# A change to a kernel

A Trainium2 kernel in raw Bass. Each change is traced through the code before it is run; then its result is given, and at the end why.

## The inputs

From the reference program:

~~~python
D_MODEL = 1024
BATCH = 1
SEQ = 256
DEPTH = 2
GRID_W = 64
NORM_EPS = 1e-6
N_DIR = 2
RW_HEADS = 8
RW_HEAD_DIM = 64
RW_WIDTH = RW_HEADS * RW_HEAD_DIM
RW_DECAY_LORA = 64
RW_ICLR_LORA = 64
RW_GATE_LORA = 128
RW_LN_EPS = 64e-5
CV_GROUPS = 8
CV_WIDTH = CV_GROUPS * 64
CV_KSIZE = 3
AT_Q_HEADS = 8
AT_KV_HEADS = 2
AT_HEAD_DIM = 64
AT_Q_BLOCK = 128
ROPE_THETA = 10000.0
N_BRANCH = 3
BRANCH_WIDTH = 512
D_FF = 4 * D_MODEL
RW_COLS = 3 * RW_WIDTH + N_DIR * RW_DECAY_LORA + N_DIR * RW_ICLR_LORA + RW_GATE_LORA
CV_COLS = 3 * CV_WIDTH
AT_COLS = (AT_Q_HEADS + 2 * AT_KV_HEADS) * AT_HEAD_DIM
GATE_COLS = N_BRANCH * D_MODEL
IN_COLS = RW_COLS + CV_COLS + AT_COLS + GATE_COLS
kernel_name = "hybrid_rwkv7_conv_gqa_gated_encoder"
_drawn_inputs = setup_inputs
def setup_inputs(seed: int = 0) -> dict:
    key = jax.random.key(seed)
    ks = jax.random.split(key, 32)
    L, D = DEPTH, D_MODEL
    nrm = lambda k, shape, s: jax.random.normal(k, shape, jnp.float32) * s
    uni = lambda k, shape, lo, hi: jax.random.uniform(k, shape, jnp.float32, lo, hi)
    return {
        "x": nrm(ks[0], (BATCH, SEQ, D), 1.0),
        "norm1_g": 1.0 + nrm(ks[1], (L, D), 0.02),
        "w_in": nrm(ks[2], (L, D, IN_COLS), D ** -0.5),
        "rw_mu_prev": uni(ks[3], (L, RW_COLS), 0.0, 0.5),
        "rw_mu_next": uni(ks[4], (L, RW_COLS), 0.0, 0.5),
        "rw_w0": uni(ks[5], (L, N_DIR, RW_WIDTH), -6.0, 1.0),
        "rw_w2": nrm(ks[6], (L, N_DIR, RW_DECAY_LORA, RW_WIDTH), 0.1),
        "rw_a0": nrm(ks[7], (L, N_DIR, RW_WIDTH), 0.5),
        "rw_a2": nrm(ks[8], (L, N_DIR, RW_ICLR_LORA, RW_WIDTH), 0.1),
        "rw_g2": nrm(ks[9], (L, RW_GATE_LORA, RW_WIDTH), RW_GATE_LORA ** -0.5),
        "rw_k_k": 0.85 + nrm(ks[10], (L, RW_WIDTH), 0.05),
        "rw_k_a": 1.0 + nrm(ks[11], (L, RW_WIDTH), 0.05),
        "rw_r_k": nrm(ks[12], (L, RW_HEADS, RW_HEAD_DIM), 0.1),
        "rw_ln_g": 1.0 + nrm(ks[13], (L, RW_WIDTH), 0.02),
        "rw_ln_b": nrm(ks[14], (L, RW_WIDTH), 0.01),
        "cv_w": nrm(ks[15], (L, CV_KSIZE, CV_WIDTH), 0.5),
        "cv_b": nrm(ks[16], (L, CV_WIDTH), 0.01),
        "at_q_g": 1.0 + nrm(ks[17], (L, AT_HEAD_DIM), 0.02),
        "at_k_g": 1.0 + nrm(ks[18], (L, AT_HEAD_DIM), 0.02),
        "w_branch": nrm(ks[19], (L, N_BRANCH, BRANCH_WIDTH, D), BRANCH_WIDTH ** -0.5),
        "w_out": nrm(ks[20], (L, D, D), D ** -0.5),
        "norm2_g": 1.0 + nrm(ks[21], (L, D), 0.02),
        "w_mlp1": nrm(ks[22], (L, D, D_FF), D ** -0.5),
        "w_mlp2": nrm(ks[23], (L, D_FF, D), D_FF ** -0.5),
    }
def setup_inputs(seed=0):
    import zlib
    import numpy as np
    out = dict(_drawn_inputs(seed))
    spreads = {}
    factors = {'rw_w2': 3.395,
     'rw_k_k': 3.057,
     'rw_ln_g': 7.789,
     'rw_ln_b': 8.0,
     'cv_b': 8.0,
     'at_q_g': 8.0,
     'at_k_g': 8.0}
    for name, (base, spread) in spreads.items():
        noise = np.random.default_rng([zlib.crc32(name.encode()), seed]).standard_normal(out[name].shape)
        drawn = base * np.exp(spread * noise) if base else spread * noise
        out[name] = __import__('jax').numpy.asarray(drawn.astype(out[name].dtype))
    for name, factor in factors.items():
        out[name] = (out[name] * factor).astype(out[name].dtype)
    return out
~~~

## The kernel

This version passes the check below. Parts that the changes do not touch are left out, as marked.

~~~python
from contextlib import ExitStack
import numpy as np
import concourse.bass as bass
from concourse import mybir
F32 = mybir.dt.float32
F32R = mybir.dt.float32r
ALU = mybir.AluOpType
ACT = mybir.ActivationFunctionType
AX = mybir.AxisListType
P = 128
D = 1024
SEQ = 256
NT = SEQ // P
KT = D // P
DEPTH = 2
H = 8
HD = 64
RW = H * HD
JT = RW // P
C = 64
FF = 4 * D
EPS = 1e-6
# ... lines 23 to 25 left out
KV = 2
# ... lines 27 to 30 left out
U_AT = U_RW + 15
U_CV = (U_AT + 6, U_AT + 9, U_AT + 18, U_AT + 21)
U_GATE = (U_AT + 12, U_AT + 24, U_AT + 30, U_AT + 36)
# ... lines 34 to 40 left out
PARAMS = {}
_at = 0
for _name, _n in (("norm1_g", KT), ("norm2_g", KT), ("mu_prev", 15), ("mu_next", 15), ("w0", 8), ("a0", 8),
                  ("k_k", 4), ("k_a", 4), ("r_k", 4), ("ln_g", 4), ("ln_b", 4), ("cv_w", 12), ("cv_b", 4)):
# ... lines 45 to 52 stand in the diff
for _name, _n in (("ident", P), ("sel", P), ("rope_c", NT * HD), ("rope_s", NT * HD), ("reset", SEQ),
                  ("incl", 2 * 2 * P), ("first", 2 * P), ("level", 2 * 5 * C), ("headsum", 2)):
    CONST[_name] = _at
# ... lines 56 to 58 left out
    def __init__(self, sem, per, start=0):
        self.sem, self.per, self.start = sem, per, start
    def after(self, layer, n):
        return self.sem, layer * self.per + (self.start + n)
def build(nc, x_in, stream, params, lora, gains, consts, out):
    with ExitStack() as ctx:
        sem = lambda name: ctx.enter_context(nc.semaphore(name))
        sig = lambda name, per, start=0: Signal(sem(name), per, start)
        bank = [ctx.enter_context(nc.psum_tensor(f"bank{i}", [P, 512], F32)) for i in range(8)]
        place = [nc.sbuf_base + (-nc.sbuf_base) % 32]
        def sb(name, shape, dt=F32):
            size = 4 * int(np.prod(shape[1:]))
            t = nc.alloc_sbuf_tensor_at(name, shape, dt, offset=place[0])
            place[0] += size + (-size) % 32
            return t
# ... lines 74 to 77 left out
        h_hi = sb("h_hi", [P, KT, SEQ], F32R)
        h_lo = sb("h_lo", [P, KT, SEQ], F32R)
        y_at = place[0]
# ... lines 81 to 86 stand in the diff
        der = sb("der", [P, NDER])
        lor = sb("lor", [P, 3, RW])
        gain = sb("gain", [P, (H + KV) * HD])
# ... lines 90 to 95 left out
        ksum = sb("ksum", [P, JT, SEQ])
        v_tok = sb("v_tok", [P, NT, RW])
        a_t = sb("a_t", [P, JT, SEQ])
        lw = sb("lw", [P, JT, SEQ])
        cum = sb("cum", [P, JT, SEQ])
        e_cum = sb("e_cum", [P, JT, SEQ])
        kr = sb("kr", [P, JT, 2, SEQ])
        kh = sb("kh", [P, JT, SEQ])
        gates_at = place[0]
        bh = sb("bh", [P, JT, SEQ])
        kh_tok = sb("kh_tok", [P, NT, RW])
        bh_tok = sb("bh_tok", [P, NT, RW])
        bq = sb("bq", [P, H, 2, P])
        kq = sb("kq", [P, H, 2, P])
        xt = sb("xt", [P, H, P])
        state = sb("state", [P, JT, P])
        s_new = sb("s_new", [P, JT, HD])
        small = sb("small", [P, 4, 16])
        cc = sb("cc", [P, SEQ])
        cz = sb("cz", [P, SEQ + 2])
        kk = nc.alloc_sbuf_tensor_at("kk", [P, JT, SEQ], F32, offset=y_at)
        y_tok = nc.alloc_sbuf_tensor_at("y_tok", [P, NT, RW], F32, offset=y_at + 4 * JT * SEQ)
        assert place[0] <= nc.sbuf_usable_end, (place[0], nc.sbuf_usable_end)
        xm = a_t[:, :, :].rearrange("p j (e s) -> p (j e) s", e=2)
# ... lines 120 to 125 stand in the diff
        xn1 = z[:, 0:8, :].rearrange("p (t a) b -> p t (a b)", t=2)
        place[0] = overlay
        yb_hi = sb("yb_hi", [P, 2 * JT, SEQ], F32R)
# ... lines 129 to 133 left out
        q_sq = sb("q_sq", [P, NT, (H + KV) * HD])
        q_rt = sb("q_rt", [P, NT, (H + KV) * HD])
        rot = sb("rot", [P, NT, (H + KV) * HD])
# ... lines 137 to 143 stand in the diff
        p_t = sb("p_t", [P, 2, NT, SEQ])
        nmx = sb("nmx", [P, 8, NT])
# ... lines 146 to 164 left out
        def con(name, n, at=0, rows=P):
            return cst[0:rows, CONST[name] + at:CONST[name] + at + n]
        def par_of(name, i):
            return par[:, PARAMS[name] + i:PARAMS[name] + i + 1]
        ident = con("ident", P)
        ident_in = sem("ident_in")
        consts_in = sem("consts_in")
# ... lines 172 to 195 left out
        kksq_s = sig("kk_squared", 1)
        nrm_ps = sig("kk_norm_in_psum", 1)
        nrm_mx = sig("kk_norm_guarded", 1)
        nrm_rs = sig("kk_rnorm", 1)
        vt_ps = sig("v_tok_in_psum", 2)
        vt_s = sig("v_tok_ready", 2)
        rnt_ps = sig("rnorm_t_in_psum", 1)
        rnt_s = sig("rnorm_t_ready", 2)
        kkn_ps = sig("rnorm_spread_in_psum", 2)
# ... lines 205 to 210 stand in the diff
        khb_s = sig("khat_bhat_ready", 4)
        tok_ps = sig("hat_tok_in_psum", 8)
# ... lines 213 to 229 left out
        u_ps = sig("u_in_psum", 8)
# ... lines 231 to 240 left out
        bon_in = sig("bonus_in", 1)
# ... lines 242 to 252 left out
        cv_s = sig("cv_ready", 4)
        cvhi_s = sig("cv_hi_ready", 1)
# ... lines 255 to 260 stand in the diff
        qt_ps = sig("qt_in_psum", 3)
        qt_s = sig("qt_ready", 3)
# ... lines 263 to 296 left out
        def _(sp):
            sp.dma_start(x[:, :, :], x_in.rearrange("(t p) d -> p t d", p=P)).then_inc(x_loaded, 16)
            sp.dma_start(cst[:, 0:P], consts[:, 0:P]).then_inc(ident_in, 16)
            with sp.Fori(0, DEPTH) as l:
# ... lines 301 to 303 left out
                sp.dma_start(par[:, :], params[l]).then_inc(pars_in, 16)
                sp.dma_start(raw[:, 1, :], stream[l, 1]).then_inc(landed[1], 16)
                sp.dma_start(cst[:, P:], consts[:, P:]).then_inc(consts_in, 16)
# ... lines 307 to 318 left out
        def _(pool):
# ... lines 320 to 322 left out
            with pool.Fori(0, DEPTH) as l:
                def lo(u, it=0):
                    s, c, k = u % RING, (u // CHUNK) % 2, u % CHUNK
                    pool.wait_ge(*hi_ready.after(l, it * MLP_BODY + u + 1))
                    pool.tensor_tensor(w_lo[:, s, :], raw[:, c, k * UNIT:(k + 1) * UNIT],
                                       w_hi[:, s, :].bitcast(F32), ALU.subtract).then_inc(lo_ready.sem, 1)
                def rsqrt(o, i, n):
                    return pool.tensor_tensor(o, i, mhalf[:, 0:n], ALU.pow)
                pool.wait_ge(*meansq.after(l, 1))
                rsqrt(rstd[:, :], mean2[:, :], 2).then_inc(rstd_s.sem, 1)
                for u in range(U_AT + RING):
# ... lines 334 to 347 stand in the diff
                rsqrt(rstd[:, :], mean2[:, :], 2).then_inc(rstd_s.sem, 1)
                for u in range(U_MLP + RING, U_MLP + 2 + MLP_BODY):
                    lo(u)
                with pool.Fori(1, 5) as it:
                    for u in range(U_MLP + 2, U_MLP + 2 + MLP_BODY):
                        lo(u, it)
                for u in range(UNITS - 2, UNITS):
                    lo(u)
        @block.scalar
        def _(act):
            with act.Fori(0, DEPTH) as l:
                def split(u, it=0):
# ... lines 360 to 364 left out
                    act.activation(w_hi[:, s, :], raw[:, c, k * UNIT:(k + 1) * UNIT],
                                   ACT.Copy).then_inc(hi_ready.sem, 1)
                def norm(n, xn):
# ... lines 368 to 374 left out
                    act.activation(xn[:, 0, :], x[:, 0, :], ACT.Identity, scale=rstd[:, 0:1]).then_inc(xn_s.sem, 1)
# ... lines 376 to 379 left out
                    for k in range(KT):
                        act.wait_ge(*ht_ps.after(l, KT * n + k + 1))
                        act.activation(h_hi[:, k, :], ht_bank(n, k)[:, 0:SEQ], ACT.Identity,
                                       scale=par_of(f"norm{n + 1}_g", k)).then_inc(hhi_s.sem, 1)
# ... lines 384 to 387 left out
                def attention_inputs(a):
                    for t in range(NT):
                        act.wait_ge(*(unit_used.after(l, U_AT + 3 * a + 3) if t else at_ps.after(l, a + 1)))
                        act.activation(qkv[:, t, a * 384:(a + 1) * 384], bank[6 + t][:, 0:384],
                                       ACT.Copy).then_inc(at_s.sem, 1)
                def gate(i, k):
                    act.wait_ge(*unit_used.after(l, U_GATE[i] + k + 1))
                    act.activation(gth(i, k), bank[gate_bank(i, k)][:, 0:SEQ], ACT.Tanh,
                                   scale=0.5).then_inc(g3_s.sem, 1)
                def split3(u):
                    for k in range(3):
                        split(u + k)
                for u in range(U_AT):
                    act.wait_ge(*unit_used.after(l, u + 1))
                    act.activation(z[:, u, :], bank[u % 4][:, 0:SEQ], ACT.Identity,
                                   scale=der[:, D_MU + u:D_MU + u + 1]).then_inc(rw_sc.sem, 1)
                    split(u + RING)
                act.wait_ge(*rw_sh.after(l, 15))
                act.activation(z[:, 12, :], z[:, 12, :], ACT.Tanh).then_inc(lora_act.sem, 1)
                act.activation(z[:, 14, :], z[:, 14, :], ACT.Tanh, scale=0.5).then_inc(lora_act.sem, 1)
# ... lines 408 to 415 stand in the diff
                    for part, th in enumerate((lw, a_t)):
# ... lines 417 to 423 stand in the diff
                                act.wait_ge(*lora_ps.after(l, 4 * d + 2 * part + j // 2 + 1))
                            at = (D_W0, D_A0)[part] + JT * d + j
# ... lines 426 to 431 stand in the diff
                    act.wait_ge(*cum_s.after(l, d + 1))
                    act.activation(e_cum[:, :, :], cum[:, :, :], ACT.Exp).then_inc(exp_s.sem, 1)
                    act.activation(lw[:, :, :], lw[:, :, :], ACT.Exp).then_inc(exp_s.sem, 1)
                    act.activation(cum[:, :, :], cum[:, :, :], ACT.Exp, scale=-1.0).then_inc(exp_s.sem, 1)
# ... lines 436 to 438 left out
                    else:
                        attention_inputs(1)
                        split3(U_CV[1])
                    for i, (o, t) in enumerate(((kh_tok, 0), (kh_tok, 1), (bh_tok, 0), (bh_tok, 1))):
                        act.wait_ge(*tok_ps.after(l, 4 * d + i + 1))
                        act.activation(o[:, t, :], bank[4 + i][:, :], ACT.Copy).then_inc(tok_s.sem, 1)
                    if d:
                        split3(U_CV[2])
                        split3(U_CV[3])
                    for i, t in enumerate(tiles_of[d]):
                        g = 2 * d + i
                        for li in range(5):
                            for e in range(2):
                                act.wait_ge(*xt_ps.after(l, 10 * g + 2 * li + e + 1))
                                act.activation(xt[:, 4 * e:4 * e + 4, :].rearrange("p a b -> p (a b)"),
                                               bank[4 + e][:, :], ACT.Copy).then_inc(xt_s.sem, 1)
                        for ci, c in enumerate(tiles_of[d]):
                            n, q = 2 * g + ci, C * c
                            act.wait_ge(*r_ps.after(l, n + 1))
                            act.activation(r_b[q:q + C, :], bank[6][q:q + C, :], ACT.Copy).then_inc(r_s.sem, 1)
                            act.wait_ge(*u_ps.after(l, n + 1))
                            act.activation(u_b[q:q + C, :], bank[7][q:q + C, :], ACT.Copy,
# ... lines 461 to 468 stand in the diff
                            act.activation(y_tok[:, t, :], bank[0][:, :], ACT.Copy).then_inc(y0_s.sem, 1)
                        split3((U_GATE[0], U_GATE[0] + 3, U_GATE[1], U_GATE[1] + 3)[g])
                for k in range(6):
                    gate(1, k)
                    split(U_GATE[2] + k)
                act.wait_ge(*cv_s.after(l, JT))
                act.wait_ge(*bon_in.after(l, 1))
                act.activation(yb_hi[:, 0:JT, :], cv, ACT.Copy).then_inc(cvhi_s.sem, 1)
                for j in range(JT):
                    if j % 2 == 0:
                        act.wait_ge(*yt_ps.after(l, j // 2 + 1))
                    ins = act.activation(e_cum[:, j, :], bank[j // 2][:, (j % 2) * SEQ:(j % 2 + 1) * SEQ], ACT.Identity,
                                         scale=par_of("ln_g", j), bias=par_of("ln_b", j))
# ... lines 482 to 484 left out
                act.activation(y_hi[:, :, :], kh[:, :, :], ACT.Copy).then_inc(yhi_s.sem, 1)
# ... lines 486 to 491 left out
                for i in range(2):
                    act.wait_ge(*qt_ps.after(l, i + 1))
                    act.activation(q_t[:, 2 * i:2 * i + 2, :].rearrange("p a b -> p (a b)"), bank[4 + i][:, :],
                                   ACT.Copy, scale=HD ** -0.5).then_inc(qt_s.sem, 1)
                act.wait_ge(*qt_ps.after(l, 3))
                act.activation(k_t[:, :], bank[6][:, 0:SEQ], ACT.Copy).then_inc(qt_s.sem, 1)
                def exps(i):
# ... lines 499 to 502 left out
                    for t in range(NT):
                        ins = act.activation(prob[:, i % 2, t, :], bank[b][:, t * SEQ:(t + 1) * SEQ], ACT.Exp,
                                             bias=nmx[:, i, t:t + 1], accum_out=rsum[:, i, t:t + 1])
# ... lines 506 to 512 left out
                for i in range(H):
# ... lines 514 to 516 left out
                    act.activation(p_t[:, i % 2, :, :].rearrange("p a b -> p (a b)"), bank[4 + i % 2][:, :],
                                   ACT.Copy).then_inc(pt_s.sem, 1)
# ... lines 519 to 522 left out
                act.wait_ge(*o_ps.after(l, H))
                for b in range(2):
                    act.activation(yb_hi[:, JT + 2 * b:JT + 2 * b + 2, :].rearrange("p a b -> p (a b)"),
                                   bank[6 + b][:, :], ACT.Copy).then_inc(ohi_s.sem, 1)
                split(U_BRANCH + RING + 7)
                for i in range(4):
                    split(U_BRANCH + RING + 8 + i)
                    for k in range(2):
                        act.wait_ge(*mg_s.after(l, 2 * i + k + 1))
                        act.activation(m_hi[:, 2 * i + k, :], twice[:, 2 * i + k, :], ACT.Copy,
                                       scale=0.5).then_inc(mhi_s.sem, 1)
# ... lines 534 to 540 left out
                def round_u(p, it=0):
                    s = p % 3
                    act.wait_ge(*us_s.after(l, 3 * it + p + 1))
                    act.activation(u_hi[:, s, :, :].rearrange("p a b -> p (a b)"), usq[:, s, :],
                                   ACT.Copy).then_inc(uhi_s.sem, 1)
# ... lines 546 to 565 left out
        def _(dve):
            dve.wait_ge(x_loaded, 16)
            dve.sem_inc(x_new.sem, 3)
            with dve.Fori(0, DEPTH) as l:
                count = [0]
                def then(ins):
                    count[0] += 1
                    ins.then_inc(dve_step, 1)
                    dve.wait_ge(dve_step, count[0])
                def norm(n, xn):
                    dve.wait_ge(*sumsq.after(l, 2 * n + 2))
                    dve.tensor_scalar(mean2[:, :], stat[:, :], 1.0 / D, EPS, ALU.mult, ALU.add).then_inc(meansq.sem, 1)
# ... lines 578 to 581 left out
                    for k in range(KT):
                        dve.wait_ge(*hhi_s.after(l, KT * n + k + 1))
                        dve.scalar_tensor_tensor(h_lo[:, k, :], ht_bank(n, k)[:, 0:SEQ], par_of(f"norm{n + 1}_g", k),
                                                 h_hi[:, k, :].bitcast(F32), ALU.mult,
                                                 ALU.subtract).then_inc(hlo_s.sem, 1)
                def derive():
                    dve.wait_ge(pars_in, (l + 1) * 16)
                    mp, mn = (par[:, PARAMS[k]:PARAMS[k] + 15] for k in ("mu_prev", "mu_next"))
# ... lines 590 to 597 stand in the diff
                for u in range(U_AT):
                    ps = bank[u % 4]
                    dve.wait_ge(*rw_sc.after(l, u + 1))
                    then(dve.scalar_tensor_tensor(z[:, u, 1:SEQ], ps[:, 0:SEQ - 1], par_of("mu_prev", u),
                                                  z[:, u, 1:SEQ], ALU.mult, ALU.add))
                    dve.scalar_tensor_tensor(z[:, u, 0:SEQ - 1], ps[:, 1:SEQ], par_of("mu_next", u),
                                             z[:, u, 0:SEQ - 1], ALU.mult, ALU.add).then_inc(rw_sh.sem, 1)
                dve.wait_ge(*rw_sh.after(l, 15))
                def convolve(i):
                    tap = lambda k: par_of("cv_w", 4 * k + i)
                    dve.wait_ge(*cc_s.after(l, i + 1))
                    dve.wait_ge(*unit_used.after(l, U_CV[i] + 2))
                    dve.tensor_tensor(cz[:, 1:SEQ + 1], bank[3][:, 0:SEQ], cc[:, :], ALU.mult).then_inc(cx_s.sem, 1)
                    dve.wait_ge(*cx_s.after(l, i + 1))
                    then(dve.tensor_scalar(cv[:, i, :], cz[:, 0:SEQ], tap(0), par_of("cv_b", i), ALU.mult, ALU.add))
                    for k in (1, 2):
                        then(dve.scalar_tensor_tensor(cv[:, i, :], cz[:, k:SEQ + k], tap(k), cv[:, i, :],
                                                      ALU.mult, ALU.add))
                def centre(t):
                    y3 = y_tok[:, t, :].rearrange("p (h v) -> p h v", v=HD)
                    sq = kh[:, 2 * t:2 * t + 2, :].rearrange("p j (a v) -> p (j a) v", v=HD)
                    mean = small[:, 0, t * H:(t + 1) * H]
                    then(dve.tensor_reduce(mean, y3, AX.X, ALU.add))
                    then(dve.tensor_scalar(mean, mean, 1.0 / HD, None, ALU.mult))
                    then(dve.tensor_tensor(y3, y3, mean.unsqueeze(2).to_broadcast([P, H, HD]), ALU.subtract))
                    then(dve.tensor_tensor(sq, y3, y3, ALU.mult))
                    then(dve.tensor_reduce(small[:, 2, t * H:(t + 1) * H], sq, AX.X, ALU.add))
                dve.wait_ge(consts_in, (l + 1) * 16)
# ... lines 626 to 636 stand in the diff
                    dve.wait_ge(*lora_th.after(l, 2 * d + 1))
                    then(dve.tensor_scalar(lw[:, :, :], lw[:, :, :], -DECAY / 2, -DECAY / 2, ALU.mult, ALU.add))
                    for j in range(JT):
                        o, i = cum[:, j, :], lw[:, j, :]
                        if d:
                            o, i = o[:, ::-1], i[:, ::-1]
# ... lines 643 to 657 stand in the diff
                            dve.tensor_tensor(v, v, bank[4 + i][:, :], ALU.mult).then_inc(kk_s.sem, 1)
# ... lines 659 to 673 stand in the diff
                    for i, t in enumerate(tiles_of[d]):
                        g = 2 * d + i
                        if g:
                            dve.wait_ge(*y_ps.after(l, g))
                        for e in range(2):
                            v = xm[:, 4 * e:4 * e + 4, :]
                            dve.wait_ge(*a_ps.after(l, 2 * g + e + 1))
                            then(dve.tensor_tensor(v, bank[4 + e][:, :].rearrange("p (a b) -> p a b", a=4),
                                                   first_mask(d), ALU.mult))
                            dve.tensor_tensor(v, v, ident4, ALU.add).then_inc(x_up.sem, 1)
# ... lines 684 to 691 left out
                        for li in range(5):
# ... lines 693 to 700 left out
                            for e in range(2):
                                if li < 4:
# ... lines 703 to 705 left out
                                    dve.tensor_tensor(v, v, bank[2 + e][:, :], ALU.add).then_inc(x_up.sem, 1)
                                else:
                                    v = xt[:, 4 * e:4 * e + 4, :].rearrange("p a b -> p (a b)")
# ... lines 709 to 724 stand in the diff
                                continue
                            dve.wait_ge(*st_ps.after(l, updates(n) + 1))
                            for e in range(2):
                                r = slice(HD * e, HD * (e + 1))
                                ins = dve.tensor_tensor(s_new[r, :, :], state[r, :, HD * e:HD * (e + 1)],
                                                        bank[1][r, :].rearrange("p (a b) -> p a b", a=JT)[
                                                            :, :, HD * e:HD * (e + 1)],
                                                        ALU.add)
                            then(ins)
                            for e in range(2):
                                r = slice(HD * e, HD * (e + 1))
                                ins = dve.tensor_tensor(state[r, :, HD * e:HD * (e + 1)], s_new[r, :, :],
                                                        e_cum[r, :, last:last + 1].to_broadcast([HD, JT, HD]), ALU.mult)
                            ins.then_inc(st_s.sem, 1)
                            dve.wait_ge(*st_s.after(l, updates(n) + 1))
                        if d:
                            dve.wait_ge(*y_ps.after(l, g + 1))
                            dve.tensor_tensor(y_tok[:, t, :], y_tok[:, t, :], bank[0][:, :],
                                              ALU.add).then_inc(y1_s.sem, 1)
                        if g == 3:
                            dve.wait_ge(*y1_s.after(l, 2))
                            centre(t)
                            dve.tensor_scalar(small[:, 2, :], small[:, 2, :], 1.0 / HD, LN_EPS, ALU.mult,
                                              ALU.add).then_inc(gn_var.sem, 1)
                        dve.wait_ge(*unit_used.after(l, U_CV[g] + 3))
                        dve.tensor_tensor(cv[:, g, :], cv[:, g, :], bank[4][:, 0:SEQ], ALU.mult).then_inc(cv_s.sem, 1)
# ... lines 751 to 759 left out
                for i in range(2):
# ... lines 761 to 764 left out
                    then(dve.scalar_tensor_tensor(flat(e_cum), bank[4 + i][:, :], 0.5, flat(e_cum), ALU.mult, ALU.add))
                    dve.wait_ge(*g_ps.after(l, i + 1))
                    dve.tensor_tensor(flat(kh), flat(e_cum), bank[6 + i][:, :], ALU.mult).then_inc(yo_s.sem, 1)
                dve.wait_ge(*yhi_s.after(l, 1))
                dve.tensor_tensor(y_lo[:, :, :], kh[:, :, :], y_hi[:, :, :].bitcast(F32),
# ... lines 770 to 772 left out
                dve.tensor_tensor(yb_lo[:, 0:JT, :], cv, yb_hi[:, 0:JT, :].bitcast(F32),
                                  ALU.subtract).then_inc(cvlo_s.sem, 1)
# ... lines 775 to 786 stand in the diff
                    qn, q2, q3 = q_rt[:, t, :], q_sq[:, t, :], rot[:, t, :]
                    cos = con("rope_c", HD, t * HD).unsqueeze(1).to_broadcast([P, NH, HD])
                    sin = con("rope_s", HD, t * HD).rearrange("p (a b c) -> p a b c", a=2, b=2)
                    then(dve.tensor_tensor(heads(qn), heads(qkv[:, t, 0:NH * HD]),
                                           a_st[:, 1, t * NH:(t + 1) * NH].unsqueeze(2).to_broadcast([P, NH, HD]),
                                           ALU.mult))
                    then(dve.tensor_tensor(qn, qn, gain[:, :], ALU.mult))
                    dve.tensor_tensor(heads(q2), heads(qn), cos, ALU.mult)
                    for a in range(2):
                        for b in range(2):
                            pick = lambda v, b: v.rearrange("p (h a b c) -> p h a b c", a=2, b=2, c=16)[:, :, a, b, :]
                            ins = dve.tensor_tensor(pick(q3, b), pick(qn, 1 - b),
                                                    sin[:, a, b, :].unsqueeze(1).to_broadcast([P, NH, 16]), ALU.mult)
                    then(ins)
# ... lines 801 to 803 left out
                    dve.tensor_tensor(qn[:, H * HD:], q2[:, H * HD:], q3[:, H * HD:], ALU.add).then_inc(rope_s.sem, 1)
                def maxes(i):
                    b = i % 2
                    dve.wait_ge(*sc_ps.after(l, i + 1))
                    dve.tensor_reduce(nmx[:, i, :], bank[b][:, :].rearrange("p (t s) -> p t s", t=NT), AX.X, ALU.max,
                                      negate=True).then_inc(mx_s.sem, 1)
                def merge_two(i):
# ... lines 811 to 813 left out
                    for k in range(2):
                        flat = lambda v: v.rearrange("p a b -> p (a b)")
                        then(dve.scalar_tensor_tensor(flat(gmul[:, k, :, :]), flat(gates(i, 3 * k, 2)), 1.0,
                                                      bank[2 + k][:, :], ALU.add, ALU.mult))
                        dve.tensor_tensor(twice[:, 2 * i + k, :], gmul[:, k, 0, :], gmul[:, k, 1, :],
# ... lines 819 to 834 stand in the diff
                    dve.wait_ge(*ohi_s.after(l, b + 1))
                    dve.tensor_tensor(flat(yb_lo), bank[6 + b][:, :], flat(yb_hi).bitcast(F32),
# ... lines 837 to 839 left out
                for i in range(4):
                    dve.wait_ge(*unit_used.after(l, U_BRANCH + KT + i + 1))
                    for k in range(2):
                        then(dve.scalar_tensor_tensor(gmul[:, k, 0, :], gth(i, 3 * k + 2), 1.0,
                                                      bank[4 + i][:, k * SEQ:(k + 1) * SEQ], ALU.add, ALU.mult))
                        v = twice[:, 2 * i + k, :]
                        dve.tensor_tensor(v, v, gmul[:, k, 0, :], ALU.add).then_inc(mg_s.sem, 1)
# ... lines 847 to 851 left out
                def residual(n, last):
                    for t in range(NT):
# ... lines 854 to 857 left out
                        for n in range(2):
                            v = x[:, t, n * 512:(n + 1) * 512]
                            dve.tensor_tensor(v, v, bank[2 * t + n][:, :], ALU.add).then_inc(x_new.sem, 1)
# ... lines 861 to 881 left out
        def _(pe):
            pe.sem_inc(unit_used.sem, 1)
            pe.wait_ge(ident_in, 16)
            with pe.Fori(0, DEPTH) as l:
                def weights(u, it=0):
                    pe.wait_ge(*lo_ready.after(l, it * MLP_BODY + u + 1))
                def columns(o, s, tiles=KT, width=P, at=0, hi=h_hi, lo=h_lo, base=0, used=True,
                            arriving=None):
                    for k in range(tiles):
# ... lines 891 to 894 left out
                        pe.matmul(o, w_hi[:, s, c], lo[:, base + k, :], start=False, stop=False)
                        ins = pe.matmul(o, w_lo[:, s, c], hi[:, base + k, :], start=False, stop=(k == tiles - 1))
                    if used:
                        ins.then_inc(unit_used.sem, 1)
                def norm(n, xn):
                    for t, ready in enumerate((xn_s, xn1_s)):
                        pe.wait_ge(*ready.after(l, n + 1))
                        for k in range(KT):
                            ins = pe.transpose(ht_bank(n, k)[:, t * P:(t + 1) * P], xn[:, t, k * P:(k + 1) * P], ident)
# ... lines 904 to 906 left out
                for u in range(U_AT):
                    weights(u)
# ... lines 909 to 919 stand in the diff
                            c = slice(k * 384, (k + 1) * 384)
                            pe.matmul(o, h_hi[:, k, tok], hi[:, c], start=(k == 0), stop=False)
                            pe.matmul(o, h_hi[:, k, tok], lo[:, c], start=False, stop=False)
                            ins = pe.matmul(o, h_lo[:, k, tok], hi[:, c], start=False, stop=(k == KT - 1))
                        if t == 0:
                            ins.then_inc(at_ps.sem, 1)
                        else:
                            ins.then_inc(unit_used.sem, 3)
                def gate(i, k):
                    g = 6 * i + k
                    weights(U_GATE[i] + k)
# ... lines 931 to 934 left out
                    columns(bank[gate_bank(i, k)][:, 0:SEQ], (U_GATE[i] + k) % RING)
                def convolution_half(i, n):
                    u, k0 = U_CV[i] + n // 2, KT // 2 * (n % 2)
# ... lines 938 to 941 left out
                    for k in range(k0, k0 + KT // 2):
                        c = slice(k * P, (k + 1) * P)
                        pe.matmul(o, w_hi[:, s, c], h_hi[:, k, :], start=(k == 0), stop=False)
                        pe.matmul(o, w_hi[:, s, c], h_lo[:, k, :], start=False, stop=False)
# ... lines 946 to 966 stand in the diff
                            ins = pe.matmul(bank[2 * part + j // 2][:, (j % 2) * SEQ:(j % 2 + 1) * SEQ],
                                            lor[HD * d:HD * (d + 1), part, j * P:(j + 1) * P],
# ... lines 969 to 971 left out
                for d in range(2):
# ... lines 973 to 976 left out
                    else:
                        pe.wait_ge(*y0_s.after(l, 2))
                        pe.wait_ge(*st_s.after(l, updates(4)))
# ... lines 980 to 1000 stand in the diff
                    for i, src in enumerate((kh, bh)):
                        pe.wait_ge(*khb_s.after(l, 2 * d + i + 1))
                        if i == 0:
                            pe.wait_ge(*(g3_s.after(l, 6) if d else at_s.after(l, 4)))
                        for t in range(NT):
                            for j in range(JT):
                                ins = pe.transpose(bank[4 + 2 * i + t][:, j * P:(j + 1) * P],
                                                   src[:, j, t * P:(t + 1) * P], ident)
                            ins.then_inc(tok_ps.sem, 1)
                    for i, t in enumerate(tiles_of[d]):
# ... lines 1011 to 1013 left out
                        if i:
                            pe.wait_ge(*(y1_s.after(l, 1) if d else y0_s.after(l, 1)))
                            pe.wait_ge(*st_s.after(l, updates(2 * g)))
                            pe.wait_ge(*cv_s.after(l, g))
                        pe.wait_ge(*khb_s.after(l, 2 * d + 2))
# ... lines 1019 to 1071 left out
                        for ci, c in enumerate(tiles_of[d]):
# ... lines 1073 to 1094 left out
                            ins.then_inc(u_ps.sem, 1)
# ... lines 1096 to 1113 left out
                pe.wait_ge(*bon_in.after(l, 1))
# ... lines 1115 to 1135 left out
                pe.wait_ge(*cv_s.after(l, JT))
# ... lines 1137 to 1165 left out
                def branch(i, b):
                    hi, lo, base = ((y_hi, y_lo, 0), (yb_hi, yb_lo, 0), (yb_hi, yb_lo, JT))[b]
# ... lines 1168 to 1267 left out
        before = (i < j) if d == 0 else (i > j)
# ... lines 1269 to 1337 left out
~~~

## The check

Each version is built for the chip and then run in the instruction-level simulator with its race detector on. The run must end, and the outputs must be finite and agree with the reference within bounds. A version can fail by a data race, a semaphore race, a deadlock, NaN or inf, wrong values, a read of memory that it has not written, or a refusal by the build. The simulator fills memory that was never written with NaN and refuses most reads of bytes that still belong to an earlier tile. The race detector takes semaphore waits and drains, with what follows from them, as order. Queue order serves between TensorE's matmuls and transposes, except in the row-tile case below; on another engine it does not order a compute instruction's write after an earlier compute instruction's read, whatever the distance. It also counts as data races, when nothing orders them, two engines on one PSUM bank and 32-partition quadrant, reads included; two matmuls from different row tiles of one tiling mode into one bank and quadrant; and two Pool instructions in which different Q7 cores both read or both write the same 16 partitions, the cores being counted from each operand's start partition. A wait on an engine's compute instruction covers its earlier compute instructions. Most reads of SBUF or PSUM bytes last written under another tensor's name are refused, padding included.

## Change 1, to the kernel above

~~~diff
--- before.py
+++ after.py
@@ -45,8 +45,8 @@
     PARAMS[_name] = _at
     _at += _n
 NPAR = _at
-D_MU, D_W0, D_A0, D_KA = 0, 15, 23, 31
-NDER = 35
+D_MU, D_W0, D_A0, D_KA, D_KB = 0, 15, 23, 31, 35
+NDER = 39
 LEVELS = (1, 2, 4, 8, 16, 32)
 CONST = {}
 _at = 0
@@ -81,6 +81,7 @@
         y_hi = sb("y_hi", [P, JT, SEQ], F32R)
         y_lo = sb("y_lo", [P, JT, SEQ], F32R)
         qkv = sb("qkv", [P, NT, QKV])
+        a_st = sb("a_st", [P, 3, 20])
         gth0 = sb("gth0", [P, 6, SEQ])
         cst = sb("cst", [P, NCONST])
         par = sb("par", [P, NPAR])
@@ -120,6 +121,8 @@
         zm = cum[:, :, :].rearrange("p j (e s) -> p (j e) s", e=2)
         r_b = lw[:, 0:2, :].rearrange("p a b -> p (a b)")
         u_b = lw[:, 2:4, :].rearrange("p a b -> p (a b)")
+        kk_sq = e_cum
+        y_flat = y_tok[:, :, :].rearrange("p t c -> p (t c)")
         rn_t = kh[0:2, :, :].rearrange("p a b -> p (a b)")
         bonus_v = kq[:, 0:4, :, :].rearrange("p a b c -> p (a b c)")
         cv = z[:, 8:12, :]
@@ -137,7 +140,6 @@
         assert place[0] <= gates_at
         place[0] = gates_at
         gth_rest = sb("gth_rest", [P, 18, SEQ])
-        a_st = sb("a_st", [P, 3, 20])
         q_t = sb("q_t", [P, 4, SEQ])
         k_t = sb("k_t", [P, SEQ])
         prob = sb("prob", [P, 2, NT, SEQ])
@@ -205,6 +207,7 @@
         kk_s = sig("kk_ready", 2)
         lora_ps = sig("lora_in_psum", 8)
         lora_th = sig("lora_tanh", 4)
+        fk_s = sig("k_factor_ready", 2)
         cum_s = sig("cum_ready", 2)
         exp_s = sig("exps_ready", 6)
         kr_s = sig("kr_ready", 2)
@@ -255,6 +258,7 @@
         cvlo_s = sig("cv_lo_ready", 1)
         at_ps = sig("qkv_in_psum", 2)
         at_s = sig("qkv_ready", 4)
+        qsq_s = sig("q_squared", 3)
         qss_s = sig("q_meansq", 1)
         qrs_s = sig("q_rstd", 1)
         rope_s = sig("roped", 2)
@@ -334,14 +338,22 @@
                     lo(u)
                 pool.wait_ge(*nrm_mx.after(l, 1))
                 rsqrt(small[:, 1, :], small[:, 0, :], 16).then_inc(nrm_rs.sem, 1)
-                for u in range(U_CV[0], U_GATE[1] + 6):
+                for u in range(U_CV[0], U_CV[1] + 3):
+                    lo(u)
+                pool.wait_ge(*at_s.after(l, 4))
+                split_at = 2 * RW - (H + KV) * HD
+                for o, v in ((y_flat[:, 0:(H + KV) * HD], qkv[:, 0, 0:(H + KV) * HD]),
+                             (y_flat[:, (H + KV) * HD:], qkv[:, 1, 0:split_at]),
+                             (cc[:, :], qkv[:, 1, split_at:(H + KV) * HD])):
+                    pool.tensor_tensor(o, v, v, ALU.mult).then_inc(qsq_s.sem, 1)
+                pool.wait_ge(*qss_s.after(l, 1))
+                rsqrt(a_st[:, 1, :], a_st[:, 0, :], 20).then_inc(qrs_s.sem, 1)
+                for u in range(U_GATE[0], U_GATE[1] + 6):
                     lo(u)
                 pool.wait_ge(*gn_var.after(l, 1))
                 rsqrt(small[:, 3, :], small[:, 2, :], 16).then_inc(gn_rs.sem, 1)
                 for u in range(U_GATE[2], U_GATE[3]):
                     lo(u)
-                pool.wait_ge(*qss_s.after(l, 1))
-                rsqrt(a_st[:, 1, :], a_st[:, 0, :], 20).then_inc(qrs_s.sem, 1)
                 for u in range(U_GATE[3], U_MLP + RING):
                     lo(u)
                 pool.wait_ge(*meansq.after(l, 2))
@@ -408,8 +420,7 @@
                 attention_inputs(0)
                 for t in range(NT):
                     act.wait_ge(*vt_ps.after(l, t + 1))
-                    act.activation(v_tok[:, t, :], bank[5 + t][:, :], ACT.Copy).then_inc(vt_s.sem, 1)
-                split3(U_CV[0])
+                    act.activation(v_tok[:, t, :], bank[4 + t][:, :], ACT.Copy).then_inc(vt_s.sem, 1)
                 for d in range(2):
                     if d:
                         act.wait_ge(*y_ps.after(l, 2))
@@ -417,7 +428,7 @@
                         if part and not d:
                             act.wait_ge(*rnt_ps.after(l, 1))
                             for b in range(2):
-                                act.activation(rn_t[:, b * 512:(b + 1) * 512], bank[6 + b][0:2, :],
+                                act.activation(rn_t[:, b * 512:(b + 1) * 512], bank[4 + b][0:2, :],
                                                ACT.Copy).then_inc(rnt_s.sem, 1)
                         for j in range(JT):
                             if j % 2 == 0:
@@ -426,6 +437,13 @@
                             ins = act.activation(th[:, j, :], bank[2 * part + j // 2][:, (j % 2) * SEQ:(j % 2 + 1) * SEQ],
                                                  ACT.Tanh, scale=0.5, bias=der[:, at:at + 1])
                         ins.then_inc(lora_th.sem, 1)
+                    act.wait_ge(*lora_th.after(l, 2 * d + 2))
+                    for j in range(JT):
+                        ins = act.activation(bh[:, j, :], a_t[:, j, :], ACT.Identity,
+                                             scale=der[:, D_KA + j:D_KA + j + 1], bias=der[:, D_KB + j:D_KB + j + 1])
+                    ins.then_inc(fk_s.sem, 1)
+                    if d == 0:
+                        split3(U_CV[0])
                     if d:
                         for k in range(2):
                             gate(0, k)
@@ -461,8 +479,7 @@
                                            scale=-1.0).then_inc(u_s.sem, 1)
                             if ci == 0:
                                 act.wait_ge(*unit_used.after(l, U_CV[g] + 1))
-                                if g:
-                                    act.wait_ge(*cv_s.after(l, g))
+                                act.wait_ge(*(cv_s.after(l, g) if g else qss_s.after(l, 1)))
                                 act.activation(cc[:, :], bank[2][:, 0:SEQ], ACT.Copy).then_inc(cc_s.sem, 1)
                         if d == 0:
                             act.wait_ge(*y_ps.after(l, g + 1))
@@ -590,8 +607,9 @@
                     mu = der[:, D_MU:D_MU + 15]
                     dve.tensor_scalar(der[:, D_W0:D_W0 + 16], par[:, PARAMS["w0"]:PARAMS["w0"] + 16], 0.5, None,
                                       ALU.mult)
-                    dve.tensor_scalar(der[:, D_KA:D_KA + 4], par[:, PARAMS["k_a"]:PARAMS["k_a"] + 4], -1.0, 1.0,
-                                      ALU.mult, ALU.add)
+                    ka = par[:, PARAMS["k_a"]:PARAMS["k_a"] + 4]
+                    dve.tensor_scalar(der[:, D_KA:D_KA + 4], ka, 0.5, None, ALU.mult)
+                    dve.tensor_scalar(der[:, D_KB:D_KB + 4], ka, -0.5, 1.0, ALU.mult, ALU.add)
                     then(dve.tensor_tensor(mu, mp, mn, ALU.add))
                     dve.tensor_scalar(mu, mu, -1.0, 1.0, ALU.mult, ALU.add).then_inc(derived.sem, 1)
                 norm(0, xn1)
@@ -626,11 +644,11 @@
                 for j in range(JT):
                     ins = dve.tensor_scalar(kk[:, j, :], z[:, 4 + j, :], par_of("k_k", j), None, ALU.mult)
                 then(ins)
-                dve.tensor_tensor(lw[:, :, :], kk[:, :, :], kk[:, :, :], ALU.mult).then_inc(kksq_s.sem, 1)
+                dve.tensor_tensor(kk_sq[:, :, :], kk[:, :, :], kk[:, :, :], ALU.mult).then_inc(kksq_s.sem, 1)
                 dve.memset(cz[:, 0:SEQ + 2:SEQ + 1], 0.0)
                 dve.memset(state[:, :, :], 0.0).then_inc(st_zero.sem, 1)
                 dve.wait_ge(*nrm_ps.after(l, 1))
-                dve.tensor_scalar(small[:, 0, :], bank[4][:, 0:16], 1e-24, None, ALU.max).then_inc(nrm_mx.sem, 1)
+                dve.tensor_scalar(small[:, 0, :], bank[7][:, 0:16], 1e-24, None, ALU.max).then_inc(nrm_mx.sem, 1)
                 dve.wait_ge(*lora_act.after(l, 2))
                 dve.tensor_scalar(z[:, 14, :], z[:, 14, :], 0.5, 0.5, ALU.mult, ALU.add).then_inc(gd_s.sem, 1)
                 for d in range(2):
@@ -643,15 +661,10 @@
                         ins = dve.tensor_tensor_scan(o, con("reset", SEQ), i, 0.0, ALU.mult, ALU.add)
                     then(ins)
                     dve.tensor_tensor(lw[:, :, :], cum[:, :, :], lw[:, :, :], ALU.subtract).then_inc(cum_s.sem, 1)
-                    dve.wait_ge(*lora_th.after(l, 2 * d + 2))
-                    then(dve.tensor_scalar(a_t[:, :, :], a_t[:, :, :], 0.5, 0.5, ALU.mult, ALU.add))
-                    for j in range(JT):
-                        ins = dve.tensor_scalar(bh[:, j, :], a_t[:, j, :], par_of("k_a", j),
-                                                der[:, D_KA + j:D_KA + j + 1], ALU.mult, ALU.add)
-                    then(ins)
-                    then(dve.tensor_tensor(bh[:, :, :], bh[:, :, :], z[:, 4:8, :], ALU.mult))
+                    dve.wait_ge(*fk_s.after(l, d + 1))
+                    kd = bh if d else ksum
+                    then(dve.tensor_tensor(kd[:, :, :], bh[:, :, :], z[:, 4:8, :], ALU.mult))
                     if d == 0:
-                        dve.tensor_copy(ksum[:, :, :], bh[:, :, :])
                         for i in range(2):
                             dve.wait_ge(*kkn_ps.after(l, i + 1))
                             v = kk[:, 2 * i:2 * i + 2, :].rearrange("p a b -> p (a b)")
@@ -659,15 +672,16 @@
                         dve.wait_ge(*kk_s.after(l, 2))
                     else:
                         dve.tensor_tensor(ksum[:, :, :], ksum[:, :, :], bh[:, :, :], ALU.add)
-                    then(dve.tensor_tensor(a_t[:, :, :], kk[:, :, :], a_t[:, :, :], ALU.mult))
+                    then(dve.scalar_tensor_tensor(a_t[:, :, :], a_t[:, :, :], 1.0, kk[:, :, :], ALU.add, ALU.mult))
                     dve.wait_ge(*exp_s.after(l, 3 * d + 1))
                     dve.tensor_tensor(kr[:, :, 1, :], z[:, 0:4, :], e_cum[:, :, :], ALU.mult)
                     dve.wait_ge(*exp_s.after(l, 3 * d + 2))
                     dve.tensor_tensor(kr[:, :, 0, :], kk[:, :, :], lw[:, :, :], ALU.mult).then_inc(kr_s.sem, 1)
                     dve.wait_ge(*exp_s.after(l, 3 * d + 3))
-                    dve.tensor_tensor(kh[:, :, :], bh[:, :, :], cum[:, :, :], ALU.mult).then_inc(khb_s.sem, 1)
+                    dve.tensor_tensor(kh[:, :, :], kd[:, :, :], cum[:, :, :], ALU.mult).then_inc(khb_s.sem, 1)
                     dve.wait_ge(*khb_s.after(l, 2 * d + 1))
-                    dve.tensor_tensor(bh[:, :, :], a_t[:, :, :], cum[:, :, :], ALU.mult).then_inc(khb_s.sem, 1)
+                    dve.scalar_tensor_tensor(bh[:, :, :], a_t[:, :, :], 0.5, cum[:, :, :], ALU.mult,
+                                             ALU.mult).then_inc(khb_s.sem, 1)
                     if d:
                         dve.wait_ge(*y_ps.after(l, 2))
                         dve.memset(state[:, :, :], 0.0).then_inc(st_zero.sem, 1)
@@ -709,16 +723,23 @@
                                     dve.wait_ge(*xt_s.after(l, 10 * g + 8 + e + 1))
                                     dve.wait_ge(*zx_ps.after(l, 2 * g + e + 1))
                                     dve.tensor_tensor(v, v, bank[4 + e][:, :], ALU.add).then_inc(xt_up.sem, 1)
+                        if g == 0:
+                            for i, (src, lo, hi) in enumerate(((y_flat, 0, 16), (cc, 16, 20))):
+                                dve.wait_ge(*qsq_s.after(l, i + 2))
+                                ins = dve.tensor_reduce(a_st[:, 2, lo:hi], src.rearrange("p (a v) -> p a v", v=HD),
+                                                        AX.X, ALU.add)
+                            then(ins)
+                            dve.tensor_scalar(a_st[:, 0, :], a_st[:, 2, :], 1.0 / HD, EPS, ALU.mult,
+                                              ALU.add).then_inc(qss_s.sem, 1)
+                        if g == 3:
+                            for j in range(JT):
+                                ins = dve.scalar_tensor_tensor(cum[:, j, :], ksum[:, j, :], par_of("r_k", j),
+                                                               z[:, j, :], ALU.mult, ALU.mult)
+                            ins.then_inc(bon_in.sem, 1)
+                            centre(t + 1)
                         for ci, c in enumerate(tiles_of[d]):
                             n = 2 * g + ci
                             last = t * P + c * C + (0 if d else C - 1)
-                            if g == 3 and ci == 0:
-                                dve.wait_ge(*u_ps.after(l, n + 1))
-                                for j in range(JT):
-                                    ins = dve.scalar_tensor_tensor(cum[:, j, :], ksum[:, j, :], par_of("r_k", j),
-                                                                   z[:, j, :], ALU.mult, ALU.mult)
-                                ins.then_inc(bon_in.sem, 1)
-                                centre(t + 1)
                             if ci:
                                 convolve(g)
                             if i and ci:
@@ -775,12 +796,6 @@
                 NH = H + KV
                 heads = lambda v: v.rearrange("p (h v) -> p h v", v=HD)
                 dve.wait_ge(*at_s.after(l, 4))
-                for t in range(NT):
-                    ins = dve.tensor_tensor(q_sq[:, t, :], qkv[:, t, 0:NH * HD], qkv[:, t, 0:NH * HD], ALU.mult)
-                then(ins)
-                then(dve.tensor_reduce(a_st[:, 2, :], q_sq[:, :, :].rearrange("p t (h v) -> p (t h) v", v=HD),
-                                       AX.X, ALU.add))
-                dve.tensor_scalar(a_st[:, 0, :], a_st[:, 2, :], 1.0 / HD, EPS, ALU.mult, ALU.add).then_inc(qss_s.sem, 1)
                 dve.wait_ge(*qrs_s.after(l, 1))
                 dve.wait_ge(gains_in, (l + 1) * 16)
                 for t in range(NT):
@@ -819,16 +834,20 @@
                                           ALU.add).then_inc(part_s.sem, 1)
                 for i in range(2):
                     maxes(i)
-                for i in range(H):
+                def normalise(i):
                     dve.wait_ge(*pe_s.after(l, i + 1))
                     then(dve.reciprocal(rinv[:, i, :], rsum[:, i, :]))
                     for t in range(NT):
                         ins = dve.tensor_scalar(prob[:, i % 2, t, :], prob[:, i % 2, t, :], rinv[:, i, t:t + 1], None,
                                                 ALU.mult)
                     ins.then_inc(pn_s.sem, 1)
+                for i in range(H):
+                    if i < 3 or i % 2 == 0:
+                        normalise(i)
                     if i + 2 < H:
                         maxes(i + 2)
                     if i >= 2 and i % 2 == 0:
+                        normalise(i + 1)
                         merge_two(i // 2 - 1)
                 for b in range(2):
                     flat = lambda v: v[:, JT + 2 * b:JT + 2 * b + 2, :].rearrange("p a b -> p (a b)")
@@ -909,11 +928,11 @@
                     if u >= 4:
                         pe.wait_ge(*rw_sh.after(l, u - 3))
                     columns(bank[u % 4][:, 0:SEQ], u % RING, arriving=None if u else 0)
-                def attention_inputs(a):
+                def attention_inputs(a, tiles):
                     s0 = (U_AT + 3 * a) % RING
                     hi, lo = (w[:, s0:s0 + 3, :].rearrange("p a b -> p (a b)") for w in (w_hi, w_lo))
                     weights(U_AT + 3 * a + 2)
-                    for t in range(NT):
+                    for t in tiles:
                         tok = slice(t * P, (t + 1) * P)
                         o = bank[6 + t][:, 0:384]
                         for k in range(KT):
@@ -946,21 +965,12 @@
                         ins = pe.matmul(o, w_lo[:, s, c], h_hi[:, k, :], start=False, stop=(k == KT - 1))
                     if k0:
                         ins.then_inc(unit_used.sem, 1)
-                attention_inputs(0)
+                attention_inputs(0, (0, 1))
                 pe.wait_ge(*rw_sh.after(l, 12))
                 for t in range(NT):
-                    if t:
-                        pe.wait_ge(*at_s.after(l, 1))
                     for j in range(JT):
-                        ins = pe.transpose(bank[5 + t][:, j * P:(j + 1) * P], z[:, 8 + j, t * P:(t + 1) * P], ident)
+                        ins = pe.transpose(bank[4 + t][:, j * P:(j + 1) * P], z[:, 8 + j, t * P:(t + 1) * P], ident)
                     ins.then_inc(vt_ps.sem, 1)
-                pe.wait_ge(consts_in, (l + 1) * 16)
-                pe.wait_ge(*kksq_s.after(l, 1))
-                for t in range(NT):
-                    for j in range(JT):
-                        ins = pe.matmul(bank[4][:, t * H + 2 * j:t * H + 2 * j + 2], lw[:, j, t * P:(t + 1) * P],
-                                        con("headsum", 2), start=True, stop=True)
-                ins.then_inc(nrm_ps.sem, 1)
                 def lora_products(d):
                     for part in range(2):
                         for j in range(JT):
@@ -980,21 +990,29 @@
                         pe.wait_ge(*cv_s.after(l, 2))
                     lora_products(d)
                     if d == 0:
+                        pe.wait_ge(consts_in, (l + 1) * 16)
+                        pe.wait_ge(*kksq_s.after(l, 1))
+                        pe.wait_ge(*at_s.after(l, 2))
+                        for t in range(NT):
+                            for j in range(JT):
+                                ins = pe.matmul(bank[7][:, t * H + 2 * j:t * H + 2 * j + 2],
+                                                kk_sq[:, j, t * P:(t + 1) * P], con("headsum", 2), start=True, stop=True)
+                        ins.then_inc(nrm_ps.sem, 1)
+                        attention_inputs(1, (0,))
                         pe.wait_ge(*nrm_rs.after(l, 1))
                         pe.wait_ge(*vt_s.after(l, 2))
-                        pe.wait_ge(*at_s.after(l, 2))
                         for j in range(JT):
                             for t in range(NT):
-                                ins = pe.transpose(bank[6 + j // 2][0:2, (j % 2) * SEQ + t * P:(j % 2) * SEQ + (t + 1) * P],
+                                ins = pe.transpose(bank[4 + j // 2][0:2, (j % 2) * SEQ + t * P:(j % 2) * SEQ + (t + 1) * P],
                                                    small[:, 1, t * H + 2 * j:t * H + 2 * j + 2], ident)
                         ins.then_inc(rnt_ps.sem, 1)
+                        attention_inputs(1, (1,))
                         pe.wait_ge(*rnt_s.after(l, 2))
                         for j in range(JT):
                             ins = pe.matmul(bank[4 + j // 2][:, (j % 2) * SEQ:(j % 2 + 1) * SEQ],
                                             con("sel", P, rows=2), rn_t[:, j * SEQ:(j + 1) * SEQ], start=True, stop=True)
                             if j % 2:
                                 ins.then_inc(kkn_ps.sem, 1)
-                        attention_inputs(1)
                     else:
                         for k in range(6):
                             gate(0, k)
~~~

### Trace

1. The diff, in order.
 - Constants: `D_KB` = 35, `NDER` 35 to 39.
 - `a_st` moves from the overlay at `gates_at` to its own place after `qkv`.
 - New views: `kk_sq = e_cum`, `y_flat` over `y_tok`.
 - New semaphores: `fk_s` (2 per layer), `qsq_s` (3 per layer).
 - Pool: three squares into `y_flat` and `cc`, and the q rsqrt moved up.
 - Act: v copies from banks 4, 5; `rn_t` from banks 4, 5; k factor into `bh`; `split3(U_CV[0])` later; `qss_s` wait before `cc` at g=0.
 - DVE: derive; `kk_sq`; norm read from bank 7; `kd`; `a_t` as (th+1)*kk; `bh` with 0.5; head reduces at g=0; bonus and `centre(t + 1)` before the chunk loop at g=3; squares removed; `normalise` reordered.
 - PE: `attention_inputs(a, tiles)`, v transposes in banks 4, 5, norm after `lora_products(0)` in bank 7, attention 1 in two parts.

2. Algebra. The old factor was k_a*(0.5 th+0.5) + 1-k_a, that is 0.5 k_a th + 1 - 0.5 k_a. `D_KA` holds 0.5 k_a and `D_KB` holds -0.5 k_a + 1, so they agree. `b` was kk*(0.5 th+0.5); now `a_t` = (th+1)*kk and `bh` = `a_t`*0.5*cum. Equal. Columns 35..38 fit in 39. Both are written before the instruction carrying `derived`, whose wait covers earlier DVE instructions.

3. Space. `der` goes 140 to 156 bytes, both padded to 160. `a_st` is 240, padded to 256. The persistent layout grows by 256 bytes; the total cannot be formed. `q_t`, `k_t`, `prob`, `p_t` fall 256 bytes relative to `gates_at`: `q_t` at 18432 still lies on the tail of `bq` and the head of `kq` (`bq` ends at 20480), `k_t` and `prob` on `kq` (ends 28672), `p_t` on 27648..31744, `kq` and `xt`. The former tenants are the same.

4. Head squares. `split_at` = 1024-640 = 384. The three widths are 640, 384 and 256; `cc` is 256 wide. Heads 0..15 are in `y_flat`, 16..19 in `cc`, matching t*10+h. `y_tok` is at `y_at+4096`, exactly `y_lo`; can Pool write while the last layer still reads `y_lo`? Pool waits `at_s` 4, which follows this layer's norm and hence the last layer's PE work. DVE reads after `qsq_s` 2 and 3. Act overwrites `cc` only after `qss_s`, issued after the reduces and a `then`; its `y_tok` copy comes later on the same path. No read is exposed.

5. Can the Pool wait cycle? `U_AT+6..U_AT+11` are rounded first, then `at_s` 4. Act does `attention_inputs(1)` and `split3(U_CV[1])` in d=0 before the groups, so both arrive. Pool then waits for `qss_s`, which DVE gives after li=4 of g=0. Group 0 needs `U_CV[0]` units only; `U_GATE[0]` = U_AT+12 is needed in d=1 and split after g=0. Ranges resume at U_AT+12 and end at U_AT+30 = `U_GATE[2]`. No unit is skipped.

6. Norm chain. PE: `lora_products(0)`, then `kksq_s`, `at_s` 2, norm in bank 7, attention tile 0 in bank 6, wait `nrm_rs`, transposes into banks 4, 5, tile 1 in bank 7, `rnt_s`, spread in banks 4, 5. DVE reads bank 7, `nrm_mx`, Pool, `nrm_rs`: that chain closes the overwrite of bank 7 by tile 1. Bank 6 was drained by `at_s` 2. `vt_s` 2 closes Act's read of banks 4, 5 before the transposes; `rnt_s` 2 closes the next. Act reaches `rnt_ps` after the first tanh; PE reaches `rnt_ps` without needing Act beyond `vt_s`. Attention 1 needs `lo_ready` U_AT+6, which Pool's first loop supplies with RING = 6. The waits for `lora_products(0)` are left out; its `z` operands come from `lora_act`, which Act gives without the norm, so no cycle shows.

7. `kk_sq` is `e_cum` by name. PE reads it before `nrm_ps`; DVE waits `nrm_ps`, later gives `cum_s`, and Act's Exp into `e_cum` waits `cum_s`. Ordered. `lw` is no longer shared with the squares, so Act's early tanh has no reader to overtake.

8. The factor in `bh`. Act waits its own `lora_th` 2d+2 before reading `a_t`; DVE waits `fk_s` before reading `bh` and before rewriting `a_t`. In d=1 Act waited `y_ps` 2 first, so PE's d=0 reads of `bh` are over. d=0: `ksum` is written by the multiply and read for `kh`. d=1: `bh` is multiplied in place, added to `ksum`, read for `kh`, then overwritten; the `then` on `a_t` and the `khb_s` wait cover those reads. Operands are `[P,1]` scale and bias, legal for ScalarE as the Trainium skill's ScalarE page describes ACTIVATE.

9. Moved work at g=3. Does writing `cum` hit `zm`? `zm` serves the doubling; DVE has waited `zx_ps` 7 and 8, and the steps after that use `xt` and r. PE's own lines there are left out. `centre(1)` writes `kh[:, 2:4, :]` as scratch: PE's feature-major `kh` products feed `kq`, which only DVE can be masking from PSUM, in the left-out lines before this block; Act's printed group lines drain only xt, r, u, `cc` and y. No DVE line for it follows, so those PE reads appear finished. `y_tok[:, 1, :]` was completed in g=2, and two `then` waits on later DVE instructions lie between.

10. Removed squares. `q_rt` is now written with no preceding `then`. Could it meet `kh`, which DVE has just read for `y_lo`? `rot` (5120 bytes) follows `q_rt` and must end by `gates_at`; `kh` is the last 4096 before `gates_at`. So `q_rt` ends before `kh`. `e_cum`, if it overlaps, was last read under `yo_s`, which precedes `yhi_s`. `q_sq` and `rot` are written after `then` waits. `a_st[:, 1]` is covered by `qrs_s`.

11. Softmax order: n0,m2; n1,m3; n2,m4,n3,merge0; m5; n4,m6,n5,merge1; m7; n6,n7,merge2. Each head once. n3 needs `pe_s` 4, hence `maxes(3)`, done at i=1. n5 needs m5 and n7 needs m7, both done. Might PE wait for merge0 before scores 3? m4 already preceded merge0 and needs scores 4, so no for scores. Act's place for `exps(3)` relative to splits is left out; seven splits over eight heads suggest units 0 and 1 only by then, which do not need merge0. A cycle remains possible but is not shown.

12. Weighing. No printed fault was found. The riskiest new access is `centre(t + 1)` and the bonus over `kh` and `cum`, closed by `dve.wait_ge(*zx_ps.after(l, 2 * g + e + 1))`; next is `normalise(i + 1)` ahead of the merge. The forecast is a pass.

Verdict before the run: it passes the check (chance of passing: 80 in 100).

### Result

The version deadlocked.

~~~text
DeadlockException: Deadlock detected!
simulate(): machine quiescent with 9 timeline(s) still parked — deadlock:
  Core 0: PE waits for DVE, DVE waits for PE.
  The program has branches, so an instruction said to be still to come may never run.
  Core 0: PE is stuck at I-4297 (EventSemaphore, just before kernel.py:1041): state_ready (Sem165) is 1 and must be >= 2. DVE I-2396 (TensorTensor, kernel.py:757) adds 1 on each pass of its loop, and DVE is stuck in that loop at I-2420; 4 more instructions would add to it.
  Core 0: DVE is stuck at I-2420 (TensorTensor, kernel.py:695): a_in_psum (Sem149) is 2 and must be >= 3. PE I-3916 (Matmult, kernel.py:1041) adds 1 on each pass of its loop, and PE is stuck in that loop at I-4297; 7 more instructions would add to it.
  Core 0: PL is stuck at I-364 (TensorTensor, kernel.py:331): hi_ready (Sem109) is 30 and must be >= 31. ACT I-731 (Activation, kernel.py:377) adds 1 on each pass of its loop, and ACT is stuck in that loop at I-1082; 116 more instructions would add to it.
  Core 0: SP is stuck at I-7739 (FusedRegOps, just before kernel.py:316): lo_ready (Sem110) is 31 and must be >= 34. PL I-230 (TensorTensor, kernel.py:331) adds 1 on each pass of its loop, and PL is stuck in that loop at I-364; 104 more instructions would add to 
~~~

## Trying a fix

PE is held at `state_ready` 1 of 2, before an A product; DVE, at its first mask, at `a_in_psum` 2 of 3. `a_ps` 3 is 2*g+e+1 with g = 1 and e = 0, so DVE has left group 0 with one state update instead of two. The new g == 0 block runs `for i, (src, lo, hi) in enumerate(...)` inside `for i, t in enumerate(tiles_of[d])`. It leaves i = 1, where group 0 needs 0. At ci = 1, `if i and ci:` is then true and `continue` skips the update. PE asks for `updates(2 * g)`, evidently 2, before group 1. Pool's `hi_ready` wait and SP's `lo_ready` wait, whose message is cut, likely follow. A repair can leave the tile loop's `i` intact. Renaming the reducer's index does this; the other new printed loops overwrite no live index.

~~~diff
--- before.py
+++ after.py
@@ -725,6 +725,6 @@
                                     dve.tensor_tensor(v, v, bank[4 + e][:, :], ALU.add).then_inc(xt_up.sem, 1)
                         if g == 0:
-                            for i, (src, lo, hi) in enumerate(((y_flat, 0, 16), (cc, 16, 20))):
-                                dve.wait_ge(*qsq_s.after(l, i + 2))
+                            for piece, (src, lo, hi) in enumerate(((y_flat, 0, 16), (cc, 16, 20))):
+                                dve.wait_ge(*qsq_s.after(l, piece + 2))
                                 ins = dve.tensor_reduce(a_st[:, 2, lo:hi], src.rearrange("p (a v) -> p a v", v=HD),
                                                         AX.X, ALU.add)
~~~

With `i` still 0 in group 0, both chunks update the state, `st_s` reaches 2 and PE can issue the products of group 1. The reducer still waits for `qsq_s` 2 and 3, and no count or space changes. The risk is a second fault beyond the deadlock: `centre(t + 1)` and the bonus moved before `u_ps`, `q_rt` without its earlier `then`, or the `normalise` order against left-out PE waits. None is shown by the printed lines, so a pass is likely. Chance of passing: 83 in 100.

The patched version passed the check.

The run confirms that restoring the tile loop's `i` ends the deadlock and that no second fault stops this version under the check; it was not run on a chip. The rename cures the fault, adds no wait and gives up no part of the change. That `updates(2 * g)` is 2 rested on a helper in left-out lines, though the message's count bears it out. The risks named in the forecast did not appear under the check.

## Why change 1 failed

A Python `for` rebinds its name in the enclosing function body, and the builder then emits whatever later `if` lines choose with the new value. That rule comes from the language and the code. Before the change, nothing printed between the header of the tile loop and `if i and ci:` rebound `i`. A chip would hang too (not run): the emitted waits cannot be met, the kind of hang the Trainium skill's page on debugging hangs lists first.

The trace in hindsight. Step 4 stopped short. It checked widths, heads and the `qsq_s` counts of the added reduce loop and closed with "No read is exposed", which holds for the reads, but it did not ask what the loop's `i` does to the enclosing body. Step 5 likewise followed DVE only as far as `qss_s`, not into the chunk loop.

The printed code had what was needed to see the skipped update: running g = 0, ci = 1 by hand past the context line `if i and ci:` would have shown it. Step 12's "No printed fault was found" therefore falls.

Step 11 left a softmax cycle possible but not shown. The patched version keeps that order and ends its run, so it has no such deadlock under the check.

To carry over. When a change adds a Python loop to a builder function, check each name it binds against later uses in the same function body, including uses on later passes of an outer loop. Here a reused `i` removed one emitted state update and its `st_s` increment.
